# A change to a kernel

A Trainium2 kernel in Tile for eight cores. Each change is traced through the code before it is run; then its result is given, and at the end why.

## The inputs

From the reference program:

~~~python
D_MODEL = 1024
BATCH = 1
SEQ = 1024
DEPTH = 1
D_MIX = D_MODEL
M_HEADS = 4
M_DH = 96
M_W = M_HEADS * M_DH
M_CHUNK = 64
M_CONV = 4
A_HEADS = 6
A_KV = 2
A_DH = 64
A_W = A_HEADS * A_DH
A_KVW = A_KV * A_DH
WINDOW = 128
S_HEADS = 4
S_DH = 64
S_W = S_HEADS * S_DH
S_BLOCK = 128
EPS = 1e-6
SPLITS = (M_W, M_W, M_HEADS, M_HEADS, M_W,
          A_W, A_KVW, A_KVW, A_W,
          S_W, S_W, S_W, S_W)
N_IN = int(sum(SPLITS))
OFFSETS = tuple(int(o) for o in np.cumsum(SPLITS)[:-1])
kernel_name = "hymba_style_mlstm_swa_stickbreak"
_drawn_inputs = setup_float32
def setup_float32(seed: int = 0) -> dict:
    key = jax.random.key(0)
    ks = jax.random.split(key, 20)
    nrm = jax.random.normal
    f32 = jnp.float32
    d = D_MODEL
    return {
        "x": nrm(ks[0], (BATCH, SEQ, d), f32),
        "c": nrm(ks[1], (BATCH, d), f32),
        "w_mod": nrm(ks[2], (DEPTH, d, 3 * d), f32) * (0.5 * d ** -0.5),
        "b_mod": nrm(ks[3], (DEPTH, 3 * d), f32) * 0.02,
        "g_pre": 1.0 + 0.05 * nrm(ks[4], (DEPTH, d), f32),
        "g_post": 1.0 + 0.05 * nrm(ks[5], (DEPTH, d), f32),
        "w_in": nrm(ks[6], (DEPTH, d, N_IN), f32) * d ** -0.5,
        "m_conv_w": nrm(ks[7], (DEPTH, M_CONV, M_W), f32) * M_CONV ** -0.5,
        "m_conv_b": nrm(ks[8], (DEPTH, M_W), f32) * 0.02,
        "m_wq": nrm(ks[9], (DEPTH, M_HEADS, M_DH, M_DH), f32) * M_DH ** -0.5,
        "m_wk": nrm(ks[10], (DEPTH, M_HEADS, M_DH, M_DH), f32) * M_DH ** -0.5,
        "m_b_i": nrm(ks[11], (DEPTH, M_HEADS), f32) * 0.1,
        "m_b_f": 3.0 + 0.5 * nrm(ks[12], (DEPTH, M_HEADS), f32),
        "m_norm_g": 1.0 + 0.05 * nrm(ks[13], (DEPTH, M_W), f32),
        "m_skip": 1.0 + 0.05 * nrm(ks[14], (DEPTH, M_W), f32),
        "a_sinks": nrm(ks[15], (DEPTH, A_HEADS), f32) * 0.5,
        "w_out": nrm(ks[16], (DEPTH, D_MIX, d), f32) * D_MIX ** -0.5,
    }
def setup_float32(seed=0):
    import zlib
    import numpy as np
    out = dict(_drawn_inputs(seed))
    spreads = {}
    factors = {'g_post': 3.543,
     'm_conv_b': 7.75,
     'm_b_i': 200.0,
     'm_norm_g': 5.603,
     'm_skip': 8.0,
     'a_sinks': 140.601}
    for name, (base, spread) in spreads.items():
        noise = np.random.default_rng([zlib.crc32(name.encode()), seed]).standard_normal(out[name].shape)
        drawn = base * np.exp(spread * noise) if base else spread * noise
        out[name] = __import__('jax').numpy.asarray(drawn.astype(out[name].dtype))
    for name, factor in factors.items():
        out[name] = (out[name] * factor).astype(out[name].dtype)
    return out
def setup_inputs():
    return {k: jnp.asarray(v).astype(jnp.bfloat16) for k, v in setup_float32(0).items()}
~~~

## The kernel

This version passes the check below.

~~~python
import numpy as np
import ml_dtypes
import concourse.bass as bass
from concourse import masks
from concourse import mybir
from concourse.libnrt import PhysicalAddress, logical_to_physical_core_id
from concourse.kernels.custom_comms.operand import get_peer_info
BF = mybir.dt.bfloat16
F32 = mybir.dt.float32
ALU = mybir.AluOpType
ACTF = mybir.ActivationFunctionType
AX = mybir.AxisListType
CORES = ("core_a", "core_b", "hbm")
GROUPS = [list(range(8))]
EPS = 1e-6
SLOPES = [2.0 ** (-8.0 * (n + 1) / 6.0) for n in range(6)]
O_MU, O_MV, O_MI, O_MZ = 0, 384, 768, 776
O_AQ, O_AK, O_AV, O_AZ = 1160, 1544, 1672, 1800
O_SQ, O_SK, O_SV, O_SZ = 2184, 2440, 2696, 2952
def input_shard_spec():
    return {
        "w_mod": (None, CORES, None),
        "c": (None, CORES),
    }
def _peer(arm, r):
    logical = arm.logical - arm.logical % 8 + r
    d = PhysicalAddress.from_phys(logical_to_physical_core_id(logical, arm.node_id_4), node_id=arm.node_id_4)
    mask = get_peer_info(arm.pa, d).peer_dma_mask
    return d, mask, bin(mask).count("1")
def _tables():
    p = np.arange(128)
    tok = 2 * (p % 64) + p // 64
    perm = np.zeros((128, 128), np.float32)
    perm[p, tok] = 1.0
    trin = -(tok[:, None] >= tok[None, :]).astype(np.float32)
    smask = np.zeros((2, 128, 4, 128), np.float32)
    mmask = np.zeros((2, 128, 2, 128), np.float32)
    for h in range(2):
        t = 2 * p + h
        for b in range(2):
            s = 128 * b + tok
            smask[h, :, 1 - b] = np.where(s[:, None] < t[None, :], 0.0, -30000.0)
            mmask[h, :, b] = np.where(s[:, None] <= t[None, :], 0.0, -1e30)
        smask[h, :, 2] = smask[h, :, 0]
    f8 = np.ones((8, 144), np.float32)
    f8[:, 0:8] = np.eye(8)
    f8[:, 8:16] = np.triu(np.ones((8, 8)), 1)
    s2 = np.concatenate([tok, tok + 128])
    rel = (128 + tok[:, None] - s2[None, :]).astype(np.float32)
    ok = (rel >= 0) & (rel < 128)
    relt = np.zeros((2, 128, 256), np.float32)
    relt[0] = np.where(ok & (s2[None, :] >= 128), rel, 1e30)
    relt[1] = np.where(ok, rel, 1e30)
    flg = np.zeros((2, 128, 1), np.float32)
    flg[1] = 1.0
    return dict(
        trin=trin.astype(ml_dtypes.bfloat16), perm=perm, f8=f8,
        smask=smask.reshape(2, 128, 512).astype(ml_dtypes.bfloat16),
        mmask=mmask.reshape(2, 128, 256).astype(ml_dtypes.bfloat16),
        relt=relt.astype(ml_dtypes.bfloat16), flg=flg,
    )
def kernel(tc, ins, outs):
    nc = tc.nc
    V, A, P, T, SP = nc.vector, nc.scalar, nc.gpsimd, nc.tensor, nc.sync
    out = outs[0]
    tabs = {k: nc.inline_tensor(v, name="tab_" + k) for k, v in _tables().items()}
    pid = nc.partition_id()
    h = nc.snap(pid % 2, min_val=0, max_val=1)
    prv = nc.snap((pid + 7) % 8, min_val=0, max_val=7)
    nz = nc.snap((pid + 7) // 8, min_val=0, max_val=1)
    with tc.sbuf_pool(name="sb", bufs=1) as sb, tc.psum_pool(name="ps", bufs=1) as pp:
        def tile(shape, dt, name, bufs=1, tag=None):
            return sb.tile(shape, dt, name=name, tag=tag or name, bufs=bufs)
        cnt = [0]
        def pst(shape, dt=F32, tag="mm", bufs=None):
            cnt[0] += 1
            return pp.tile(shape, dt, name=f"{tag}{cnt[0]}", tag=tag, bufs=bufs or {"mm": 2, "x": 5, "acc": 1}[tag])
        def after(b, a):
            b, a = getattr(b, "ins", b), getattr(a, "ins", a)
            tc.add_manual_dep(b, a.name, mybir.DependencyInfo(mybir.DependencyClass.NoSync, mybir.DependencyReason.DATA), reason="order")
            return b
        ms = tc.manual_schedule()
        ms.__enter__()
        zer = tile([128, 128], BF, "zer")
        zer5 = tile([128, 512], BF, "zer5")
        V.memset(zer5[:], 0.0)
        V.memset(zer[:], 0.0)
        xb2 = tile([128, 2, 1024], BF, "xb2")
        rowsA = tile([32, 128], BF, "rowsA")
        ident_ = tile([128, 128], BF, "ident_")
        ident = ident_[:]
        negones_ = tile([128, 128], BF, "negones_")
        negones = negones_[:]
        V.memset(negones, -1.0)
        rowsG = tile([8, 128], BF, "rowsG")
        r8 = lambda ap: ap.rearrange("o (j p) -> (o j) p", p=128)
        ccol = tile([128, 1], BF, "ccol")
        wm = tile([128, 3072], BF, "wm")
        wmv = ins["w_mod"][0]
        trin_ = tile([128, 128], BF, "trin_")
        trin = trin_[:]
        A.dma_start(out=ccol[:], in_=ins["c"].rearrange("o p -> p o"))
        A.dma_start(out=wm[:, 0:1024], in_=wmv[:, 0:1024])
        A.dma_start(out=wm[:, 1024:2048], in_=wmv[:, 1024:2048])
        A.preload_act_table_set("silu_and_others")
        P.dma_start(out=rowsA[8:32], in_=r8(ins["b_mod"]))
        P.dma_start(out=rowsA[0:8], in_=r8(ins["g_pre"]))
        masks.make_identity(nc, ident)
        rowsB = tile([28, 96], BF, "rowsB")
        P.dma_start(out=rowsB[0:16], in_=ins["m_conv_w"][0].rearrange("k (g c) -> (k g) c", c=96))
        P.dma_start(out=rowsB[16:20], in_=ins["m_conv_b"].rearrange("o (g c) -> (o g) c", c=96))
        P.dma_start(out=rowsB[20:24], in_=ins["m_norm_g"].rearrange("o (g c) -> (o g) c", c=96))
        P.dma_start(out=rowsB[24:28], in_=ins["m_skip"].rearrange("o (g c) -> (o g) c", c=96))
        P.dma_start(out=rowsG[:], in_=r8(ins["g_post"]))
        wi = ins["w_in"][0].rearrange("(k p) c -> p k c", p=128)
        bulk = []
        def bulk_dma(o, i, depth=680000):
            size = 2 if o.dtype == BF else 4
            for n_ in o.shape:
                size *= n_
            d = SP.dma_start(out=o, in_=i)
            ahead = 0
            for d0, s0 in reversed(bulk):
                if ahead >= depth:
                    tc.add_manual_dep(d.ins, d0.ins.name, mybir.DependencyInfo(mybir.DependencyClass.Sync, mybir.DependencyReason.DATA), reason="bulk depth")
                    break
                ahead += s0
            bulk.append((d, size))
        def xload(b, who):
            xv = ins["x"][0, bass.ds(who * 128, 128)].rearrange("(t h) d -> h t d", h=2)
            for hh in range(2):
                bulk_dma(xb2[64 * hh:64 * hh + 64, b], xv[hh])
        xload(1, pid)
        xload(0, prv)
        def wload(name, c0, n, parts=2):
            w = tile([128, 8, n], BF, name)
            st = 8 // parts
            for a in range(parts):
                bulk_dma(w[:, st * a:st * a + st], wi[:, st * a:st * a + st, c0:c0 + n])
            return w
        bif = tile([128, 2, 4], BF, "bif")
        wG = wload("wG", O_MI, 8, 1)
        wS = wload("wS", O_SQ, 512, 8)
        flg = tile([128, 1], F32, "flg")
        bulk_dma(flg[:], tabs["flg"][bass.ds(nz, 1)].rearrange("o p c -> (o p) c"))
        f8 = tile([8, 144], F32, "f8")
        bulk_dma(f8[:], tabs["f8"][:, :])
        ident8, stril8, ones8 = f8[:, 0:8], f8[:, 8:16], f8[:, 16:144]
        erow = f8[:, 16:144]
        perm = tile([128, 128], F32, "perm")
        bulk_dma(perm[:], tabs["perm"][:, :])
        wMu = wload("wMu", O_MU, 384, 4)
        wqk = tile([96, 2, 4, 96], BF, "wqk")
        bulk_dma(wqk[:, 0], ins["m_wq"][0].rearrange("g d e -> d g e"))
        bulk_dma(wqk[:, 1], ins["m_wk"][0].rearrange("g d e -> d g e"))
        wMv = wload("wMn", O_MV, 384, 4)
        relt = tile([128, 256], BF, "relt")
        bulk_dma(relt[:], tabs["relt"][bass.ds(nz, 1)].rearrange("o p c -> (o p) c"))
        snk = tile([128, 6], BF, "snk")
        bulk_dma(snk[:], ins["a_sinks"][0:1, :].partition_broadcast(128).rearrange("p o f -> p (o f)"))
        mmask = tile([128, 2, 128], BF, "mmask")
        bulk_dma(mmask[:], tabs["mmask"][bass.ds(h, 1)].rearrange("o p (b t) -> (o p) b t", b=2))
        wA = wload("wA", O_AQ, 640, 4)
        wSv = wload("wSv", O_SV, 256, 2)
        bulk_dma(wm[:, 2048:3072], wmv[:, 2048:3072])
        wZm = wload("wZm", O_MZ, 384, 4)
        wZs = wload("wZs", O_SZ, 256, 2)
        wZa = wload("wZa", O_AZ, 384, 4)
        smask = tile([128, 4, 128], BF, "smask")
        bulk_dma(smask[:], tabs["smask"][bass.ds(h, 1)].rearrange("o p (b t) -> (o p) b t", b=4))
        bulk_dma(trin, tabs["trin"][:, :])
        wo = ins["w_out"][0]
        wo_as = tile([128, 5, 1024], BF, "wo_as")
        wo_m = tile([96, 4, 1024], BF, "wo_m")
        wov = wo[384:1024].rearrange("(b p) d -> p b d", p=128)
        wov2 = wo[0:384].rearrange("(g p) d -> p g d", p=96)
        for b in range(5):
            bulk_dma(wo_as[:, b:b + 1], wov[:, b:b + 1], 200000)
        for gg in range(4):
            bulk_dma(wo_m[:, gg:gg + 1], wov2[:, gg:gg + 1], 200000)
        mhalf = tile([128, 4], F32, "mhalf")
        V.memset(mhalf[:], -0.5)
        gmod = tile([128, 8], F32, "gmod")
        epsc = tile([128, 1], F32, "epsc")
        V.memset(epsc[:], EPS)
        onesr = tile([128, 128], F32, "onesr")
        V.memset(onesr[:], 1.0)
        onesb = tile([128, 128], BF, "onesb")
        V.memset(onesb[:], 1.0)
        vMs = tile([128, 8, 97], BF, "vMs")
        V.memset(vMs[:, :, 96:97], 1.0)
        moda = tile([128, 8, 16], F32, "moda")
        gMs, gMr = [tile([128, 8, 2], F32, n) for n in ("gMs", "gMr")]
        qkMs, qkMr = [tile([96, 8, 192], BF, n) for n in ("qkMs", "qkMr")]
        vMr = tile([128, 8, 97], BF, "vMr")
        qkSs, qkSr = [tile([64, 8, 192], BF, n) for n in ("qkSs", "qkSr")]
        vSs, vSr = [tile([128, 8, 40], F32, n) for n in ("vSs", "vSr")]
        ymS, ymr = [tile([96, 8, 64], BF, n) for n in ("ymS", "ymr")]
        ysS, ysr = [tile([128, 8, 64], BF, n) for n in ("ysS", "ysr")]
        shared = [moda, gMr, qkMr, vMr, qkSr, vSr, ymr, ysr]
        cc_ctx = tc.collective(replica_groups=GROUPS, shared_outs=[s_[:] for s_ in shared], sems=8)
        cc = cc_ctx.__enter__()
        def coll(k, out_ap, in_ap, **pat):
            inc = cc.remote_dma_broadcast_einops(out_ap, in_ap, remote_sem=cc.sems[k], **pat)
            trig = cc.last_trigger
            cc.wait_inc(cc.sems[k], inc, acquire=[out_ap])
            return trig
        A2A = dict(rearrange="R p S f -> S p R f")
        S = {}
        def keep_warm(n):
            if S.get("live") is not None:
                live = S["live"]
                for _ in range(n):
                    T.matmul(live, zer[:], zer5[:, 0:live.shape[1]], start=False, stop=False, skip_group_check=True)
                return
            warm = pst([128, 512], tag="acc")
            for _ in range(n):
                T.matmul(warm[:], zer[:], zer5[:], start=True, stop=True, skip_group_check=True)
        keep_warm(6)
        A.activation(ccol[:], ccol[:], ACTF.Silu)
        A.preload_act_table_set("natural_log_exp_and_others")
        tps = pst([128, 32], BF)
        T.transpose(tps[:], rowsA[:], ident[0:32, 0:32])
        colA = tile([128, 32], F32, "colA")
        V.tensor_copy(colA[:], tps[:])
        V.tensor_scalar(colA[:, 8:32], colA[:, 8:32], 0.125, None, ALU.mult)
        V.tensor_scalar(colA[:, 16:24], colA[:, 16:24], 0.125, None, ALU.add)
        mps = pst([128, 16])
        for j in range(16):
            T.matmul(mps[:, j:j + 1], wm[:, 128 * j:128 * (j + 1)], ccol[:], start=True, stop=True)
        junk = tile([128, 1024], BF, "junk")
        ssx = tile([128, 3], F32, "ssx")
        rx = tile([128, 2], F32, "rx")
        xn = tile([128, 2, 1024], BF, "xn")
        KD = 5
        xo = [pst([128, KD, 128], BF, tag="x"), pst([128, 8 - KD, 128], BF, tag="x")]
        tl = {1: [xo[k // KD][:, k % KD] for k in range(8)]}
        modm = tile([128, 16], F32, "modm")
        hT = tile([128, 8, 2, 128], BF, "hT")
        gs = tile([128, 8], F32, "gs")
        modf = tile([128, 16], F32, "modf")
        def norm1(b):
            if b == 0:
                A.activation(junk[:], xb2[:, b], ACTF.Square, accum_out=ssx[:, b:b + 1])
            else:
                A.activation(junk[:, 0:640], xb2[:, b, 0:640], ACTF.Square, accum_out=ssx[:, b:b + 1])
                V.scalar_tensor_tensor(junk[:, 640:1024], xb2[:, b, 640:1024], 1.0, xb2[:, b, 640:1024], ALU.mult, ALU.mult, accum_out=ssx[:, 2:3])
                V.tensor_tensor(ssx[:, b:b + 1], ssx[:, b:b + 1], ssx[:, 2:3], ALU.add)
            A.activation(rx[:, b:b + 1], ssx[:, b:b + 1], ACTF.Ln, bias=epsc[:], scale=1.0 / 1024)
            A.activation(rx[:, b:b + 1], rx[:, b:b + 1], ACTF.Exp, scale=-0.5)
        def norm2(b):
            V.tensor_scalar(xn[:, b], xb2[:, b], rx[:, b:b + 1], None, ALU.mult)
        def norm3(b, tiles):
            for k in range(8):
                T.transpose(tiles[k], xn[:, b, 128 * k:128 * (k + 1)], ident)
        def modulate(b, tiles, ks, act):
            for k in ks:
                if act:
                    A.activation(hT[:, k, b], tiles[k], ACTF.Identity, bias=modf[:, k:k + 1], scale=gs[:, k:k + 1])
                else:
                    V.tensor_scalar(hT[:, k, b], tiles[k], gs[:, k:k + 1], modf[:, k:k + 1], ALU.mult, ALU.add)
        V.tensor_tensor(modm[:], mps[:], colA[:, 8:24], ALU.add)
        norm1(1)
        tpb = pst([96, 28], BF)
        T.transpose(tpb[:], rowsB[:], ident[0:28, 0:28])
        tpg = pst([128, 8], BF)
        T.transpose(tpg[:], rowsG[:], ident[0:8, 0:8])
        keep_warm(2)
        cdiag = tile([96, 4, 4, 96], BF, "cdiag")
        def cdiags(gg):
            P.tensor_tensor(cdiag[:, gg], ident[0:96, 0:96].unsqueeze(1).to_broadcast([96, 4, 96]), cw[:, gg].unsqueeze(2).to_broadcast([96, 4, 96]), ALU.mult)
        coll(0, moda[:], modm[:], repeat="R p f -> S p R f")
        P.dma_start(out=bif[:, 0], in_=ins["m_b_i"][0:1, :].partition_broadcast(128).rearrange("p o f -> p (o f)"))
        P.dma_start(out=bif[:, 1], in_=ins["m_b_f"][0:1, :].partition_broadcast(128).rearrange("p o f -> p (o f)"))
        V.tensor_scalar(xn[:, 1], xb2[:, 1], rx[:, 1:2], None, ALU.mult)
        colB = tile([96, 28], F32, "colB")
        V.tensor_copy(colB[:], tpb[:])
        V.tensor_scalar(colB[:, 20:24], colB[:, 20:24], 0.5, None, ALU.mult)
        V.tensor_scalar(colB[:, 24:28], colB[:, 24:28], 0.25, None, ALU.mult)
        cw = colB[:, 0:16].rearrange("p (k g) -> p g k", k=4)
        colG = tile([128, 8], BF, "colG")
        V.tensor_copy(colG[:], tpg[:])
        norm3(1, tl[1])
        norm1(0)
        cdiags(0)
        keep_warm(5)
        V.tensor_reduce(modf[:], moda[:].rearrange("p r f -> p f r"), AX.X, ALU.add)
        V.tensor_tensor(gs[:], modf[:, 8:16], colA[:, 0:8], ALU.mult)
        modulate(1, tl[1], range(0, KD), False)
        modulate(1, tl[1], range(KD, 8), True)
        def proj(ps, lhs, rhs):
            for k in range(8):
                T.matmul(ps, lhs(k), rhs(k), start=(k == 0), stop=(k == 7))
        own = lambda k: hT[:, k, 1]
        both = lambda k: hT[:, k].rearrange("p b t -> p (b t)")
        gh = lambda ap: ap.rearrange("p (g h) f -> p g h f", h=2)
        hU = tile([128, 8, 2, 66], BF, "hU")
        def prev_t():
            xp = [pst([128, KD, 128], BF, tag="x"), pst([128, 8 - KD, 128], BF, tag="x")]
            tl[0] = [xp[k // KD][:, k % KD] for k in range(8)]
            norm3(0, tl[0])
        def g_proj():
            psg = pst([128, 8])
            proj(psg[:], own, lambda k: wG[:, k])
            gsrc = psg[:].rearrange("p (q g) -> p g q", q=2).unsqueeze(2).to_broadcast([128, 4, 2, 2])
            bsrc = bif[:].rearrange("p q g -> p g q").unsqueeze(2).to_broadcast([128, 4, 2, 2])
            V.tensor_tensor(gh(gMs[:]), gsrc, bsrc, ALU.add)
            coll(1, gMr[:], gMs[:], **A2A)
        def mv_proj():
            S["n"] = psn = pst([128, 384])
            proj(psn[:], own, lambda k: wMv[:, k])
        def mv_evict():
            A.copy(gh(vMs[:])[:, :, 0, 0:96], S["n"][:].rearrange("p (g w) -> p g w", g=4))
        def hu_own():
            V.tensor_copy(hU[:, :, :, 2:66], hT[:, :, 1].rearrange("p k (q t) -> p k q t", q=2))
        def prev_d():
            modulate(0, tl[0], range(0, KD), False)
        def prev_a():
            modulate(0, tl[0], range(KD, 8), True)
        def hu_halo():
            V.tensor_scalar(hU[:, :, :, 0:2], hT[:, :, 0].rearrange("p k (q t) -> p k q t", q=2)[:, :, :, 62:64], flg[:], None, ALU.mult)
        qkv = qkSs[:].rearrange("p (b e h) f -> p b e h f", e=2, h=2)
        def sq_proj():
            S["sq"] = psq_ = pst([128, 2, 128], tag="x")
            for b in range(2):
                proj(psq_[:, b], lambda k: wS[:, k, 128 * b:128 * b + 128], own)
        def sk_proj():
            S["sk"] = psk_ = pst([128, 2, 128], tag="x")
            for b in range(2):
                proj(psk_[:, b], lambda k: wS[:, k, 256 + 128 * b:256 + 128 * b + 128], own)
        def sq_evict():
            for e in range(2):
                rows = slice(64 * e, 64 * e + 64)
                A.copy(qkv[:, :, e, :, 128:192], S["sq"][rows].rearrange("p b (h t) -> p b h t", h=2))
        def sk_evict():
            for e in range(2):
                rows = slice(64 * e, 64 * e + 64)
                V.tensor_scalar(qkv[:, :, e, 0, 0:128], S["sk"][rows], 0.125, None, ALU.mult)
            V.tensor_copy(gh(qkSs[:])[:, :, 1, 0:128], gh(qkSs[:])[:, :, 0, 0:128])
            coll(4, qkSr[:], qkSs[:], **A2A)
        def sv_proj():
            S["sv"] = psv = pst([128, 256])
            proj(psv[:], own, lambda k: wSv[:, k])
        def sv_evict():
            A.copy(gh(vSs[:, :, 0:32].bitcast(BF)), S["sv"][:].rearrange("p (g w) -> p g w", g=4).unsqueeze(2).to_broadcast([128, 4, 2, 64]))
            coll(5, vSr[:], vSs[:], **A2A)
        def g_gate():
            gps = pst([128, 8])
            for j in range(8):
                T.matmul(gps[:, j:j + 1], wm[:, 2048 + 128 * j:2048 + 128 * (j + 1)], ccol[:], start=True, stop=True)
            V.tensor_tensor(vSs[:, :, 32:40], gps[:].unsqueeze(1).to_broadcast([128, 8, 8]), colA[:, 24:32].unsqueeze(1).to_broadcast([128, 8, 8]), ALU.add)
        NP = 4
        PW = 1024 // NP
        zts = [tile([128, 7, PW], BF, f"zt{q}", tag=("wS", "zt1", "zt2", "zt3")[q]) for q in range(NP)]
        yf = tile([8, 128], F32, "yf")
        yc = tile([8, 128], F32, "yc")
        li = tile([8, 128], F32, "li")
        nlf = tile([8, 128], F32, "nlf")
        nB = tile([8, 128], F32, "nB")
        av_ = tile([8, 128], F32, "av_")
        Mg = tile([8, 128], F32, "Mg")
        nBh = tile([8, 64], F32, "nBh")
        Mh = tile([8, 64], F32, "Mh")
        blk = tile([8, 8, 64], F32, "blk")
        msc = tile([1, 9], F32, "msc")
        mm_ = tile([8, 64], F32, "mm_")
        Mrow = tile([128, 4, 128], F32, "Mrow")
        acol = tile([128, 12], F32, "acol")
        emn = tile([128, 4], F32, "emn")
        argd = tile([128, 2, 4, 128], F32, "argd", tag="xn")
        half_t = lambda ap: ap.rearrange("r (t q) -> r q t", q=2)[:, bass.ds(h, 1), :].rearrange("r o t -> r (o t)")
        def gate0():
            S["g"] = gps = pst([8, 2, 128])
            for q in range(2):
                T.matmul(gps[:, q], gMr[:, :, q], perm[:], start=True, stop=True)
        def gate1():
            gps = S["g"]
            A.activation(yc[:], gps[:, 1], ACTF.Exp, scale=-1.0)
            A.activation(yc[:], yc[:], ACTF.Ln, bias=1.0)
            V.tensor_scalar(yf[:], gps[:, 1], -1.0, None, ALU.mult)
            V.tensor_copy(li[:], gps[:, 0])
            V.memset(msc[:, 0:1], 0.0)
        def gate2():
            V.scalar_tensor_tensor(nlf[:], yf[:], 40.0, yc[:], ALU.max, ALU.min)
            V.tensor_tensor_scan(nB[:], ones8, nlf[:], 0.0, ALU.mult, ALU.add)
            ops_ = pst([8, 1])
            T.matmul(ops_[:], stril8, nB[:, 127:128], start=True, stop=True)
            V.scalar_tensor_tensor(av_[:], nB[:], ops_[:], li[:], ALU.add, ALU.add)
            V.tensor_tensor_scan(Mg[:], ones8, av_[:], -1e30, ALU.mult, ALU.max)
            V.tensor_scalar(nBh[:], half_t(nB[:]), ops_[:], None, ALU.add)
        def gate3():
            mps1 = pst([1, 8])
            T.matmul(mps1[:], Mg[:, 127:128], ident8, start=True, stop=True)
            V.tensor_tensor_scan(msc[:, 1:9], ones8[0:1, 0:8], mps1[:], 0.0, ALU.mult, ALU.max)
        def gate4():
            mps2 = pst([8, 1])
            T.matmul(mps2[:], msc[:, 0:8], onesr[0:1, 0:1], start=True, stop=True)
            V.tensor_scalar(Mh[:], half_t(Mg[:]), mps2[:], None, ALU.max)
            V.tensor_tensor(mm_[:], Mh[:], nBh[:], ALU.subtract)
        def gate5():
            V.tensor_tensor(blk[:], Mh[:].unsqueeze(1).to_broadcast([8, 8, 64]), ident8.unsqueeze(2).to_broadcast([8, 8, 64]), ALU.mult)
            mrp = pst([128, 8, 64])
            T.matmul(mrp[:].rearrange("p r t -> p (r t)"), erow[:, 0:128], blk[:].rearrange("p r t -> p (r t)"), start=True, stop=True)
            aps = pst([128, 16])
            for q in range(2):
                T.matmul(aps[64 * q:64 * q + 64, 0:8], av_[:].rearrange("r (t q) -> r q t", q=2)[:, q], ident8, start=True, stop=True)
                T.matmul(aps[64 * q:64 * q + 64, 8:12], mm_[:], ident8.rearrange("k (i q) -> k q i", q=2)[:, q], start=True, stop=True)
            A.copy(Mrow[:].rearrange("p i t -> p (i t)"), mrp[:].rearrange("p r t -> p (r t)"))
            V.tensor_copy(acol[:], aps[:, 0:12])
            V.tensor_scalar(emn[:], acol[:, 8:12], -1.0, 40.0, ALU.mult, ALU.min)
        def gate6():
            for b in range(2):
                V.scalar_tensor_tensor(argd[:, b], Mrow[:], -1.0, mmask[:, b].unsqueeze(1).to_broadcast([128, 4, 128]), ALU.mult, ALU.add)
        uT = tile([96, 4, 3, 66], BF, "uT")
        cu = tile([96, 4, 128], BF, "cu")
        cue = tile([96, 4, 128], F32, "cue")
        U = {}
        def u_head(gg):
            if gg % 2 == 0:
                U[gg // 2] = pst([96, 2, 2, 66], tag="x")
            proj(U[gg // 2][:, gg % 2], lambda k: wMu[:, k, 96 * gg:96 * gg + 96], lambda k: hU[:, k])
        def u_evict(b):
            A.copy(uT[:, 2 * b:2 * b + 2, 0:2], U[b][:])
        def u_shift():
            V.tensor_copy(uT[:, :, 2, 0:65], uT[:, :, 0, 1:66])
        def conv(b):
            if b == 0:
                U["c"] = psc = pst([96, 4, 128])
                T.matmul(psc[:], rowsB[:], ident[0:28, 16:20].unsqueeze(2).to_broadcast([28, 4, 128]), start=True, stop=False, skip_group_check=True)
            psc = U["c"]
            for gg in (2 * b, 2 * b + 1):
                for kk in range(4):
                    o = 2 + (kk - 3) // 2
                    c = (kk + 1) % 2
                    T.matmul(psc[:, gg], cdiag[:, gg, kk], uT[:, gg, c:c + 2, o:o + 64], start=False, stop=(kk == 3), skip_group_check=True)
        def conv_act():
            A.activation(cue[:], U["c"][:], ACTF.Tanh, scale=0.5)
        def conv_fin():
            V.scalar_tensor_tensor(cu[:], cue[:], 1.0, U["c"][:], ALU.add, ALU.mult)
        def qk_mm():
            U["q"] = pst([96, 4, 128])
            U["k"] = pst([96, 4, 128])
            for gg in range(4):
                T.matmul(U["q"][:, gg], wqk[:, 0, gg], cu[:, gg], start=True, stop=True)
            for gg in range(4):
                T.matmul(U["k"][:, gg], wqk[:, 1, gg], cu[:, gg], start=True, stop=True)
        def qk_evict():
            A.activation(gh(qkMs[:])[:, :, :, 128:192], U["q"][:].rearrange("p g (h t) -> p g h t", h=2), ACTF.Identity, scale=float(0.5 * 96 ** -0.5))
        def qk_evict2():
            V.tensor_scalar(gh(qkMs[:])[:, :, 0, 0:128], U["k"][:], 0.5, None, ALU.mult)
            V.tensor_copy(gh(qkMs[:])[:, :, 1, 0:128], gh(qkMs[:])[:, :, 0, 0:128])
            coll(3, qkMr[:], qkMs[:], **A2A)
        LAY = (
            ((7, 0, 384, 128), (6, 128, 384, 128), (5, 256, 256, 256)),
            ((4, 0, 256, 256), (2, 256, 128, 256)),
            ((2, 0, 384, 128), (3, 128, 128, 384)),
            ((1, 0, 0, 512),),
            ((0, 0, 0, 512),),
        )
        OFF = {7: (0, 128), 6: (128, 128), 5: (256, 256), 4: (512, 256), 2: (768, 384), 3: (1152, 384), 1: (1536, 512), 0: (2048, 512)}
        WHERE = {}
        for b_, ent in enumerate(LAY):
            for j_, o_, c_, n_ in ent:
                WHERE.setdefault(j_, []).append((b_, o_, c_, n_))
        spb = tile([128, 2560], BF, "spb")
        atb = tile([128, 2560], BF, "atb")
        spt = {j: spb[:, o:o + n] for j, (o, n) in OFF.items()}
        att = {j: atb[:, o:o + n] for j, (o, n) in OFF.items()}
        X = {}
        accs = tile([128, 2, 512], BF, "accs")
        p76 = tile([128, 128], BF, "p76")
        vS2 = tile([128, 8, 2, 64], BF, "vS2")
        def st_z(b):
            X[b] = x_ = pst([128, 512], tag="x")
            if b == 0:
                T.matmul(x_[:], ident, smask[:].rearrange("p b t -> p (b t)"), start=True, stop=False, skip_group_check=True)
            elif b <= 2:
                T.matmul(x_[:], zer[:], zer5[:], start=True, stop=False, skip_group_check=True)
            for j, o, c, n in LAY[b]:
                T.matmul(x_[:, o:o + n], qkSr[:, j, 0:128], qkSr[:, c // 64:(c + n) // 64, 128:192], start=(b > 2), stop=False, skip_group_check=True)
                if b > 0 and c == 128 * (j // 2):
                    T.matmul(x_[:, o:o + 128], ident, smask[:, 1 - j % 2], start=False, stop=False, skip_group_check=True)
        def st_sp(b):
            A.activation(spb[:, 512 * b:512 * b + 512], X[b][:], ACTF.Softplus)
        def suffix_mm(j, lhs, rhs, c0):
            for b, o, c, n in WHERE[j]:
                lo = max(c, c0)
                if lo < c + n:
                    T.matmul(X[b][:, o + lo - c:o + n], lhs, rhs[:, lo - c0:c + n - c0], start=False, stop=False, skip_group_check=True)
        def st_t(b):
            if b == 0:
                for j in (7, 6, 5):
                    suffix_mm(j, trin, spt[j], 128 * (j // 2))
                suffix_mm(6, negones, spt[7], 384)
                suffix_mm(5, negones, p76[:], 384)
            elif b == 1:
                suffix_mm(4, trin, spt[4], 256)
                suffix_mm(4, negones, spt[5], 256)
                suffix_mm(4, negones, p76[:], 384)
            elif b == 2:
                for j in (3, 2):
                    suffix_mm(j, trin, spt[j], 128)
                    suffix_mm(j, negones, accs[:, 0, 256:512], 256)
                suffix_mm(2, negones, spt[3], 128)
            elif b == 3:
                suffix_mm(1, trin, spt[1], 0)
                suffix_mm(1, negones, accs[:, 1, 128:512], 128)
            else:
                suffix_mm(0, trin, spt[0], 0)
                suffix_mm(0, negones, accs[:, 1, 128:512], 128)
                suffix_mm(0, negones, spt[1], 0)
        def st_acc(gi):
            if gi == 0:
                V.tensor_tensor(p76[:], spt[7], spt[6], ALU.add)
            elif gi == 1:
                V.tensor_tensor(accs[:, 0, 256:512], spt[5], spt[4], ALU.add)
                V.tensor_tensor(accs[:, 0, 384:512], accs[:, 0, 384:512], p76[:], ALU.add)
            else:
                V.tensor_tensor(accs[:, 1, 128:512], spt[3], spt[2], ALU.add)
                V.tensor_tensor(accs[:, 1, 256:512], accs[:, 1, 256:512], accs[:, 0, 256:512], ALU.add)
        def st_a(b):
            A.activation(atb[:, 512 * b:512 * b + 512], X[b][:], ACTF.Exp)
        def st_v(gi):
            if gi == 0:
                S["av"] = pst([128, 512], tag="acc")
                S["live"] = S["av"][:]
                T.matmul(S["av"][:], zer[:], zer5[:], start=True, stop=False, skip_group_check=True)
            for j in ((7, 6, 5, 4), (3, 2), (1, 0))[gi]:
                T.matmul(S["av"][:, 128 * (j // 2):512], vS2[:, j].rearrange("p d c -> p (d c)"), att[j], start=False, stop=(j == 0), skip_group_check=True)
            if gi == 2:
                S["live"] = None
        def tab_sp():
            A.preload_act_table_set("softplus")
        def tab_exp():
            A.preload_act_table_set("exp_and_others")
        def vm_send():
            V.tensor_copy(gh(vMs[:])[:, :, 1, 0:96], gh(vMs[:])[:, :, 0, 0:96])
            coll(2, vMr[:], vMs[:], **A2A)
        def zt_clear(q):
            P.memset(zts[q][:], 0.0)
        def st_vdup():
            P.tensor_copy(vS2[:], vSr[:, :, 0:32].bitcast(BF).unsqueeze(2).to_broadcast([128, 8, 2, 64]))
        def st_out():
            A.activation(ysS[:].rearrange("p r t -> p (r t)"), S["av"][:], ACTF.Copy, scale=0.5)
            coll(7, ysr[:], ysS[:], **A2A)
        Pm = {}
        ssm = tile([128, 4], F32, "ssm")
        dab = tile([128, 4], F32, "dab")
        jk2 = tile([128, 4, 96], F32, "jk2")
        hn = tile([128, 4, 96], BF, "hn")
        ec = tile([128, 6], F32, "ec")
        def ml_d(j):
            S["D", j] = D = tile([128, 128], BF, f"D{j}")
            A.activation(D[:], argd[:, j % 2, j // 2], ACTF.Exp, bias=acol[:, j:j + 1])
        def ml_f(i):
            if i == 0:
                V.tensor_tensor(ec[:].rearrange("p (i b) -> p i b", b=2), acol[:, 0:6].rearrange("p (i b) -> p i b", b=2), Mrow[:, 1:4, 0:1].to_broadcast([128, 3, 2]), ALU.subtract)
                A.activation(ec[:], ec[:], ACTF.Exp)
            n = 384 - 128 * i
            S["F", i] = F = tile([128, n], F32, f"F{i}")
            A.activation(F[:], Mrow[:].rearrange("p i t -> p (i t)")[:, 512 - n:512], ACTF.Exp, bias=Mrow[:, i + 1, 0:1], scale=-1.0)
        def ml_p(j):
            i = j // 2
            c0 = 128 * i
            n = 512 - c0
            ps = pst([128, 512], tag="x")
            T.matmul(ps[:, 0:n], qkMr[:, j, 0:128], qkMr[:, c0 // 64:8, 128:192], start=True, stop=True)
            Pm[j] = tile([128, 512], BF, f"Pm{j}")
            V.tensor_tensor(Pm[j][:, c0:c0 + 128], ps[:, 0:128], S["D", j][:], ALU.mult)
            if n > 128:
                V.scalar_tensor_tensor(Pm[j][:, c0 + 128:512], ps[:, 128:n], ec[:, j:j + 1], S["F", i][:], ALU.mult, ALU.mult)
        def ml_num(i):
            if i == 0:
                S["num"] = pst([128, 4, 97], tag="acc")
                S["live"] = S["num"][:].rearrange("p i c -> p (i c)")
                T.matmul(S["live"], zer[:], zer5[:, 0:388], start=True, stop=False, skip_group_check=True)
            num = S["num"]
            for j in range(2 * i + 2):
                T.matmul(num[:, i], Pm[j][:, 128 * i:128 * i + 128], vMr[:, j], start=False, stop=(j == 2 * i + 1), skip_group_check=True)
            if i == 3:
                S["live"] = None
        def ml_norm():
            num = S["num"]
            A.activation(jk2[:], num[:, :, 0:96], ACTF.Square)
            V.tensor_reduce(ssm[:], jk2[:], AX.X, ALU.add)
        def ml_norm2():
            num = S["num"]
            V.tensor_copy(dab[:], num[:, :, 96])
            V.scalar_tensor_tensor(dab[:], dab[:], -1.0, dab[:], ALU.mult, ALU.max)
            V.tensor_tensor(dab[:], dab[:], emn[:], ALU.max)
            V.tensor_tensor(dab[:], dab[:], dab[:], ALU.mult)
            V.tensor_scalar(dab[:], dab[:], EPS, None, ALU.mult)
        def ml_norm3():
            V.scalar_tensor_tensor(ssm[:], ssm[:], 1.0 / 96, dab[:], ALU.mult, ALU.add)
            P.tensor_tensor(ssm[:], ssm[:], mhalf[:, 0:4], ALU.pow)
        def ml_out():
            V.tensor_tensor(hn[:], S["num"][:, :, 0:96], ssm[:].unsqueeze(2).to_broadcast([128, 4, 96]), ALU.mult)
        def ml_out2():
            hps = pst([96, 4, 128], BF)
            for i in range(4):
                T.transpose(hps[:, i], hn[:, i], ident)
            V.tensor_copy(ymS[:].rearrange("p r t -> p (r t)"), hps[:].rearrange("p i t -> p (i t)"))
            coll(6, ymr[:], ymS[:], **A2A)
        qA = tile([128, 3, 128], BF, "qA")
        kA = tile([128, 2, 256], BF, "kA")
        avN = tile([128, 2, 128], BF, "avN")
        snf = tile([128, 6], F32, "snf")
        Sf = tile([128, 6, 256], F32, "Sf", tag="wMu")
        mx = tile([128, 6], F32, "mx")
        sbias = tile([128, 6, 256], F32, "sbias")
        ngm = tile([128, 6], F32, "ngm")
        es = tile([128, 6], F32, "es")
        Pa = tile([128, 6, 256], BF, "Pa")
        sums = tile([128, 6], F32, "sums")
        PT = tile([128, 6, 2, 128], BF, "PT", tag="wSv")
        ya = tile([128, 3, 128], BF, "ya")
        def sw_q():
            S["swq"] = psq = pst([128, 3, 128])
            for b in range(3):
                proj(psq[:, b], lambda k: wA[:, k, 128 * b:128 * b + 128], own)
        def sw_qe():
            A.activation(qA[:], S["swq"][:], ACTF.Identity, scale=0.125)
        def sw_k():
            S["swk"] = psk = pst([128, 256])
            proj(psk[:], lambda k: wA[:, k, 384:512], both)
        def sw_ke():
            for kv in range(2):
                V.tensor_copy(kA[64 * kv:64 * kv + 64, kv], S["swk"][64 * kv:64 * kv + 64])
            for kv in range(2):
                V.tensor_copy(kA[64 - 64 * kv:128 - 64 * kv, kv], kA[64 * kv:64 * kv + 64, kv])
        def sw_v():
            S["swv"] = psav = pst([128, 2, 128])
            for b in range(2):
                proj(psav[:, b], lambda k: hT[:, k, b], lambda k: wA[:, k, 512:640])
        def sw_ve():
            A.activation(avN[:], S["swv"][:], ACTF.Copy, scale=0.5)
        def sw_s(n):
            b, e = n // 2, n % 2
            ps = pst([128, 256])
            rows = slice(64 * e, 64 * e + 64)
            T.matmul(ps[:], qA[rows, b], kA[rows, n // 3], start=True, stop=True)
            V.tensor_tensor_reduce(Sf[:, n], ps[:], sbias[:, n], 1.0, snf[:, n:n + 1], ALU.add, ALU.max, mx[:, n:n + 1])
        def sw_b(n):
            P.tensor_scalar(sbias[:, n], relt[:], float(-SLOPES[n]), None, ALU.mult)
        def sw_max0():
            V.tensor_copy(snf[:], snk[:])
        def sw_max2():
            V.tensor_scalar(ngm[:], mx[:], -1.0, None, ALU.mult)
            V.tensor_tensor(es[:], snf[:], mx[:], ALU.subtract)
        def sw_e(a):
            for n in range(3 * a, 3 * a + 3):
                A.activation(Pa[:, n], Sf[:, n], ACTF.Exp, bias=ngm[:, n:n + 1], accum_out=sums[:, n:n + 1])
            if a:
                A.activation(es[:], es[:], ACTF.Exp)
        def sw_n():
            V.tensor_tensor(sums[:], sums[:], es[:], ALU.add)
            V.reciprocal(sums[:], sums[:])
        def sw_t(b):
            S["tp", b] = tp = pst([128, 2, 2, 128], BF)
            for e in range(2):
                for kb in range(2):
                    T.transpose(tp[:, e, kb], Pa[:, 2 * b + e, 128 * kb:128 * kb + 128], ident)
        def sw_te(b):
            V.tensor_copy(PT[:, 2 * b:2 * b + 2], S["tp", b][:])
        yan = tile([128, 6, 64], BF, "yan")
        def sw_v2():
            psa = pst([128, 6, 64])
            for n in range(6):
                kv = n // 3
                for kb in range(2):
                    T.matmul(psa[:, n], PT[:, n, kb], avN[:, kb, 64 * kv:64 * kv + 64], start=(kb == 0), stop=(kb == 1))
            S["psa"] = psa
        def sw_y():
            V.tensor_tensor(yan[:], S["psa"][:], sums[:].unsqueeze(2).to_broadcast([128, 6, 64]), ALU.mult)
        def sw_o():
            S["ya"] = psb = pst([128, 3, 128], BF, tag="acc")
            for b in range(3):
                T.transpose(psb[:, b], yan[:, 2 * b:2 * b + 2].rearrange("p n d -> p (n d)"), ident)
        zM = tile([96, 4, 128], BF, "zM")
        zA = tile([128, 3, 128], BF, "zA")
        zS = tile([128, 2, 128], BF, "zS")
        skc = tile([96, 4, 128], BF, "skc")
        ngz = tile([96, 4, 128], BF, "ngz")
        skz = tile([96, 4, 128], BF, "skz")
        ym = tile([96, 4, 128], BF, "ym")
        ys = tile([128, 2, 128], BF, "ys")
        def z_proj(name, shape, w, n, m):
            S[name] = ps = pst(shape, tag="x")
            for b in range(n):
                proj(ps[:, b], lambda k: w[:, k, m * b:m * b + m], own)
        def z_act(name, shape):
            S[name, "e"] = e = tile(shape, F32, name + "e")
            A.activation(e[:], S[name][:], ACTF.Tanh, scale=0.5)
        def z_fin(name, z):
            V.scalar_tensor_tensor(z[:], S[name, "e"][:], 1.0, S[name][:], ALU.add, ALU.mult)
        def sk_pre():
            P.tensor_tensor(skc[:], cu[:], colB[:, 24:28].unsqueeze(2).to_broadcast([96, 4, 128]), ALU.mult)
        def ya_fin():
            V.tensor_tensor(ya[:], S["ya"][:], zA[:], ALU.mult)
        def emn_exp():
            A.activation(emn[:], emn[:], ACTF.Exp)
        def ym_pre():
            V.tensor_tensor(skz[:], skc[:], zM[:], ALU.mult)
            V.tensor_tensor(ngz[:], zM[:], colB[:, 20:24].unsqueeze(2).to_broadcast([96, 4, 128]), ALU.mult)
        def ym_fin():
            V.tensor_tensor(ym[:], ymr[:].rearrange("p (g h) t -> p g (h t)", h=2), ngz[:], ALU.mult)
            V.tensor_tensor(ym[:], ym[:], skz[:], ALU.add)
        def ys_fin():
            for e in range(2):
                rows = slice(64 * e, 64 * e + 64)
                yv = ysr[rows].rearrange("p (b e h) t -> p b e h t", e=2, h=2)[:, :, e]
                V.tensor_tensor(ys[rows].rearrange("p b (h t) -> p b h t", h=2), yv, zS[rows].rearrange("p b (h t) -> p b h t", h=2), ALU.mult)
        ggc = tile([128, 8], F32, "ggc")
        ggr = tile([128, 1024], F32, "ggr")
        ggd = tc.dram_tile([1024], F32, name="ggd")
        def gg_pre():
            V.tensor_reduce(gmod[:], vSr[:, :, 32:40].rearrange("p r f -> p f r"), AX.X, ALU.add)
            P.tensor_tensor(ggc[:], gmod[:], colG[:], ALU.mult)
        def gg_dma():
            SP.dma_start(out=ggd[:].rearrange("(j p) -> p j", p=128), in_=ggc[:])
            SP.dma_start(out=ggr[:], in_=ggd[:].unsqueeze(0).partition_broadcast(128).rearrange("p o f -> p (o f)"))
        fin = tile([128, 1024], BF, "fin")
        so = tile([128, 3], F32, "so")
        ro = tile([128, 1], F32, "ro")
        yg = tile([128, 1024], F32, "yg", tag="wm")
        first = [True, True]
        def o_alloc():
            S["po"] = [pst([128, 512], tag="x") for _ in range(2)]
        def out_mm(items, halves, last):
            po = S["po"]
            for half in halves:
                for n_, (l, r) in enumerate(items):
                    T.matmul(po[half][:], l, r[:, 512 * half:512 * half + 512], start=first[half], stop=(last and n_ == len(items) - 1), skip_group_check=True)
                    first[half] = False
        def o_m(halves=(0, 1), last=False):
            out_mm([(ym[:, gg], wo_m[:, gg]) for gg in range(4)], halves, last)
        def o_s(halves=(0, 1), last=False):
            out_mm([(ys[:, b], wo_as[:, 3 + b]) for b in range(2)], halves, last)
        def o_a(halves=(0, 1), last=False):
            out_mm([(ya[:, b], wo_as[:, b]) for b in range(3)], halves, last)
        def zM_proj():
            z_proj("zM", [96, 4, 128], wZm, 4, 96)
        def zS_proj():
            z_proj("zS", [128, 2, 128], wZs, 2, 128)
        def zA_proj():
            z_proj("zA", [128, 3, 128], wZa, 3, 128)
        def zM_act():
            z_act("zM", [96, 4, 128])
        def zS_act():
            z_act("zS", [128, 2, 128])
        def zA_act():
            z_act("zA", [128, 3, 128])
        def zM_fin():
            z_fin("zM", zM)
        def zS_fin():
            z_fin("zS", zS)
        def zA_fin():
            z_fin("zA", zA)
        norm2(0)
        g_proj()
        hu_own()
        cdiags(1)
        sq_proj()
        prev_t()
        prev_d()
        prev_a()
        hu_halo()
        sk_proj()
        sq_evict()
        sk_evict()
        gate0()
        gate1()
        tab_exp()
        u_head(0)
        u_head(1)
        cdiags(2)
        u_evict(0)
        gate2()
        u_head(2)
        cdiags(3)
        gate3()
        u_head(3)
        u_evict(1)
        u_shift()
        gate4()
        sw_b(0)
        sw_b(1)
        sw_b(2)
        sw_b(3)
        sw_b(4)
        sw_b(5)
        conv(0)
        conv(1)
        conv_act()
        gate5()
        mv_proj()
        mv_evict()
        conv_fin()
        qk_mm()
        qk_evict()
        qk_evict2()
        vm_send()
        sw_max0()
        gate6()
        sw_k()
        sw_ke()
        sw_q()
        sw_qe()
        ml_f(0)
        ml_d(0)
        ml_d(1)
        sw_s(0)
        sw_s(1)
        ml_f(1)
        ml_d(2)
        ml_d(3)
        sw_s(2)
        g_gate()
        sv_proj()
        sv_evict()
        sw_s(3)
        zM_proj()
        zM_act()
        sw_s(4)
        sw_s(5)
        sw_max2()
        ml_p(0)
        ml_p(1)
        zM_fin()
        ml_f(2)
        ml_d(4)
        ml_d(5)
        ml_d(6)
        ml_d(7)
        zS_proj()
        zS_act()
        ml_p(2)
        ml_p(3)
        sw_e(0)
        sw_e(1)
        zS_fin()
        ml_num(0)
        ml_num(1)
        zA_proj()
        zA_act()
        ml_p(4)
        ml_p(5)
        ml_p(6)
        ml_p(7)
        ml_num(2)
        ml_num(3)
        emn_exp()
        tab_sp()
        st_vdup()
        ml_norm2()
        ml_norm()
        ml_norm3()
        zA_fin()
        sw_n()
        st_z(0)
        st_sp(0)
        st_z(1)
        st_sp(1)
        st_z(2)
        st_sp(2)
        ml_out()
        ml_out2()
        st_z(3)
        st_sp(3)
        st_z(4)
        st_sp(4)
        tab_exp()
        sk_pre()
        ym_pre()
        st_acc(0)
        sw_v()
        sw_ve()
        sw_t(0)
        sw_te(0)
        st_t(0)
        st_t(1)
        st_a(0)
        st_acc(1)
        sw_t(1)
        sw_te(1)
        st_t(2)
        st_a(1)
        st_a(2)
        st_acc(2)
        sw_t(2)
        sw_te(2)
        st_t(3)
        st_a(3)
        st_t(4)
        st_a(4)
        sw_v2()
        sw_y()
        gg_pre()
        gg_dma()
        st_v(0)
        st_v(1)
        st_v(2)
        st_out()
        sw_o()
        zt_clear(0)
        zt_clear(1)
        zt_clear(2)
        zt_clear(3)
        ya_fin()
        ym_fin()
        o_alloc()
        keep_warm(4)
        o_m()
        o_a((0, 1))
        ys_fin()
        o_s((0,), True)
        po = S["po"]
        o_s((1,), True)
        A.activation(junk[:, 0:512], po[0][:], ACTF.Square, scale=1.0 / 32, accum_out=so[:, 0:1])
        V.tensor_scalar(so[:, 2:3], so[:, 0:1], EPS, None, ALU.add)
        V.tensor_tensor(yg[:, 0:512], po[0][:], ggr[:, 0:512], ALU.mult)
        A.activation(junk[:, 512:1024], po[1][:], ACTF.Square, scale=1.0 / 32, accum_out=so[:, 1:2])
        V.tensor_tensor(ro[:], so[:, 2:3], so[:, 1:2], ALU.add)
        P.tensor_tensor(ro[:], ro[:], mhalf[:, 0:1], ALU.pow)
        V.tensor_tensor(yg[:, 512:1024], po[1][:], ggr[:, 512:1024], ALU.mult)
        for q in range(NP):
            cs = slice(PW * q, PW * q + PW)
            V.scalar_tensor_tensor(fin[:, cs], yg[:, cs], ro[:], xb2[:, 1, cs], ALU.mult, ALU.add)
        cc_ctx.__exit__(None, None, None)
        ms.__exit__(None, None, None)
        with tc.collective(replica_groups=GROUPS, shared_outs=[z_[:] for z_ in zts], sems=NP) as cf:
            for arm in tc.SwitchCoreId([mybir.EngineType.Pool], n=128):
                r = arm.logical % 8
                if r != 0:
                    d, mask, _ = _peer(arm, 0)
                    for q in range(NP):
                        cf.remote_dma(zts[q][:, r - 1], fin[:, PW * q:PW * q + PW], remote_sem=cf.sems[q], pid=d.pnc, routing_id=d.rid, dma_engine_mask=mask)
                else:
                    cf.wait_entry_barrier(synchronizes=[])
                    total = sum(_peer(arm, q)[2] for q in range(1, 8))
                    for q in range(NP):
                        cf.wait_inc(cf.sems[q], total, acquire=[zts[q][:]])
        ov = out[0].rearrange("(r t h) d -> h t r d", r=8, h=2)
        for q in range(NP):
            cs = slice(PW * q, PW * q + PW)
            if q % 2 == 0:
                cs2 = slice(PW * q, PW * q + 2 * PW)
                SP.dma_start(out=ov[0][:, 0, cs2], in_=fin[0:64, cs2])
                A.dma_start(out=ov[1][:, 0, cs2], in_=fin[64:128, cs2])
            SP.dma_start(out=ov[0][:, 1:8, cs], in_=zts[q][0:64])
            A.dma_start(out=ov[1][:, 1:8, cs], in_=zts[q][64:128])
~~~

## The check

Each version is built for the chip and then run in the instruction-level simulator with its race detector on. The run must end, and the outputs must be finite and agree with the reference within bounds. A version can fail by a data race, a semaphore race, a deadlock, NaN or inf, wrong values, a read of memory that it has not written, or a refusal by the build. The simulator fills memory that was never written with NaN and refuses most reads of bytes that still belong to an earlier tile. Tile gives a tile its slot at its first write; tiles of one tag take their slots in the order in which the code first writes them, while other ready work may be reordered; a deadlock over slots is found when the kernel is built.

## Change 1, to the kernel above

~~~diff
--- before.py
+++ after.py
@@ -399,9 +399,9 @@
             V.tensor_tensor(mm_[:], Mh[:], nBh[:], ALU.subtract)
         def gate5():
             V.tensor_tensor(blk[:], Mh[:].unsqueeze(1).to_broadcast([8, 8, 64]), ident8.unsqueeze(2).to_broadcast([8, 8, 64]), ALU.mult)
-            mrp = pst([128, 8, 64])
+            mrp = pst([128, 8, 64], tag="x")
             T.matmul(mrp[:].rearrange("p r t -> p (r t)"), erow[:, 0:128], blk[:].rearrange("p r t -> p (r t)"), start=True, stop=True)
-            aps = pst([128, 16])
+            aps = pst([128, 16], tag="x")
             for q in range(2):
                 T.matmul(aps[64 * q:64 * q + 64, 0:8], av_[:].rearrange("r (t q) -> r q t", q=2)[:, q], ident8, start=True, stop=True)
                 T.matmul(aps[64 * q:64 * q + 64, 8:12], mm_[:], ident8.rearrange("k (i q) -> k q i", q=2)[:, q], start=True, stop=True)
@@ -438,8 +438,8 @@
         def conv_fin():
             V.scalar_tensor_tensor(cu[:], cue[:], 1.0, U["c"][:], ALU.add, ALU.mult)
         def qk_mm():
-            U["q"] = pst([96, 4, 128])
-            U["k"] = pst([96, 4, 128])
+            U["q"] = pst([96, 4, 128], tag="x")
+            U["k"] = pst([96, 4, 128], tag="x")
             for gg in range(4):
                 T.matmul(U["q"][:, gg], wqk[:, 0, gg], cu[:, gg], start=True, stop=True)
             for gg in range(4):
@@ -627,7 +627,7 @@
             for kv in range(2):
                 V.tensor_copy(kA[64 * kv:64 * kv + 64, kv], S["swk"][64 * kv:64 * kv + 64])
             for kv in range(2):
-                V.tensor_copy(kA[64 - 64 * kv:128 - 64 * kv, kv], kA[64 * kv:64 * kv + 64, kv])
+                P.tensor_copy(kA[64 - 64 * kv:128 - 64 * kv, kv], kA[64 * kv:64 * kv + 64, kv])
         def sw_v():
             S["swv"] = psav = pst([128, 2, 128])
             for b in range(2):
@@ -700,8 +700,8 @@
         def emn_exp():
             A.activation(emn[:], emn[:], ACTF.Exp)
         def ym_pre():
-            V.tensor_tensor(skz[:], skc[:], zM[:], ALU.mult)
-            V.tensor_tensor(ngz[:], zM[:], colB[:, 20:24].unsqueeze(2).to_broadcast([96, 4, 128]), ALU.mult)
+            P.tensor_tensor(skz[:], skc[:], zM[:], ALU.mult)
+            P.tensor_tensor(ngz[:], zM[:], colB[:, 20:24].unsqueeze(2).to_broadcast([96, 4, 128]), ALU.mult)
         def ym_fin():
             V.tensor_tensor(ym[:], ymr[:].rearrange("p (g h) t -> p g (h t)", h=2), ngz[:], ALU.mult)
             V.tensor_tensor(ym[:], ym[:], skz[:], ALU.add)
~~~

### Trace

1. Hunks in order.
   - `gate5`: `mrp` and `aps` move from PSUM tag "mm" (2 bufs) to "x" (5 bufs).
   - `qk_mm`: `U["q"]` and `U["k"]` move from "mm" to "x".
   - `sw_ke`: the two partition-moving copies inside `kA` go from `V` to `P`.
   - `ym_pre`: the two multiplies writing `skz` and `ngz` go from `V` to `P`.
   - No shape, semaphore or index changes.

2. PSUM space. `mrp` [128, 8, 64] F32 is 512 × 4 = 2048 bytes per partition, one bank. `aps` is 64 bytes, and `U["q"]` and `U["k"]` are 4·128·4 = 2048 bytes each. The "x" slots already hold [128, 512] F32, so the slot size stays one bank. The pool stays at 2 + 5 + 1 = 8 banks, exactly the eight that the chip has.

3. Is there a slot cycle on "x"? The tiles in order of first write, numbered:
   - 1, 2: `xo`; 3: `sq`; 4, 5: `xp`; 6: `sk`; 7, 8: `U[0]`, `U[1]`; 9, 10: `mrp`, `aps`; 11, 12: q, k.
   - 13: zM; 14, 15: `ml_p(0)`, `ml_p(1)`; 16: zS; 17, 18: `ml_p(2)`, `ml_p(3)`; 19: zA; 20–23: `ml_p(4)` to `ml_p(7)`; 24–28: `st_z(0)` to `st_z(4)`; 29, 30: `po`.

   In the strictest reading, tile n waits for the last reader of tile n−5.
   - 6 waits for 1 and 7 for 2: `modulate(1, ...)` is written long before.
   - 8 waits for 3: `sq_evict()` stands before `u_head(2)`.
   - 9 and 10 wait for 4 and 5: `prev_d()` and `prev_a()` are earlier.
   - 11 waits for 6: `sk_evict()` is earlier. 12 waits for 7: `u_evict(0)` is earlier.
   - 13 waits for 8: `u_evict(1)` is earlier.

   Every new tile waits only for a reader written before it.

4. The later trips on "x".
   - 14 and 15 wait for 9 and 10, which `A.copy(Mrow...)` and `V.tensor_copy(acol[:], aps[:, 0:12])` read inside `gate5`.
   - 16 waits for q, read by `qk_evict`; 17 waits for k, read by `qk_evict2`.
   - 18 waits for zM, whose last reader `zM_fin()` stands before `ml_p(2)`.
   - 19 and 20 wait for `ml_p(0)` and `ml_p(1)`, evicted inside their own functions.
   - 21 waits for zS, and `zS_fin()` comes before `zA_proj()`.
   - 24 waits for zA, and `zA_fin()` comes before `st_z(0)`.
   - 29 and 30 wait for `X[0]` and `X[1]`, last read by `st_a(0)` and `st_a(1)`, before `o_alloc()`.

   No forward wait exists anywhere along the list.

5. Does removing four tiles from "mm" harm the rest of that tag? Around the change the order is now `mps2`, `U["c"]`, n, `swk`, `swq`, then the `sw_s` tiles. `U["c"]` stays live until `conv_fin`. The tile n takes the other slot, freed by `V.tensor_scalar(Mh[:], ..., mps2[:], ...)` and earlier readers. `swk` takes the slot of `U["c"]`, and `conv_fin()` is written before `sw_k()`. `swq` takes the slot of n, and `mv_evict()` is earlier. With `U["c"]` live, `gate5` formerly needed its two tiles beside it in a two-slot tag, so pressure on "mm" only falls.

6. Written bits and stale bytes in the moved tiles. `mrp` is written by one `start=True` matmul over all 512 columns. `aps` has, for q = 0 and 1, columns 0:8 and 8:12 on partitions 64q to 64q+63; the reader takes `aps[:, 0:12]`, all of it written. Each of those four matmuls is a complete group, so a later clear of the bits in the bank loses no partial sum. `U["q"]` and `U["k"]` have four `start=True` matmuls each, covering 4 × 128 columns on 96 partitions, and the readers use exactly that. The earlier contents of the "x" slots are never added to or read.

7. Do the moved tiles bring a bank conflict? Each is alone in its bank while live. ScalarE reads `mrp` while TensorE may write `aps`: different banks. ScalarE reads q and VectorE reads k: different banks. Reuse waits on the tile's release, which depends on every accessor, so no two engines meet in one bank.

8. `sw_ke` on GpSimd. Both operands are slices of `kA`, an SBUF bf16 tile, so the PSUM ban of the Trainium skill's GPSIMD page is not touched; the copies out of `S["swk"]`, which is PSUM, stay on `V`. For kv = 0: source partitions 0–63, destination 64–127, plane 0. For kv = 1: source 64–127, destination 0–63, plane 1. The starts 0 and 64 lie on quadrant boundaries, 64 partitions each, and dim 0 steps one row. Is a shifted copy legal when "core *k* owns partitions [16k, 16k+15]"? That text describes the split of the work; the skill states no rule that input and output must start at one partition. This stays a residual doubt, since none of the printed `P` compute instructions shifts partitions.

9. Ordering of these copies. The sources are written by `V`, so Tile puts a semaphore between. The two copies touch different planes: kv = 0 reads and writes plane 0 only, kv = 1 plane 1 only. So the hazard of the Trainium skill's GPSIMD page, a Pool instruction reading partitions that another core wrote in the preceding one, does not arise between them. `sw_s(n)` reads `kA[rows, n // 3]` on TensorE and gets a wait on Pool where it reads a half that `P` wrote (n = 1 and n = 4). Every half is written: `kA` plane 0 rows 0–63 by `V` and 64–127 by `P`; plane 1 the reverse.

10. `ym_pre` on GpSimd. `skc`, `zM`, `skz` and `ngz` are bf16 [96, 4, 128] in SBUF, and `colB[:, 20:24]` is F32 broadcast with stride 0. The neighbour `sk_pre` already has this very form on `P`: bf16 times broadcast F32 into bf16. Does `skz` read `skc` stale, the preceding Pool output? All operands start at partition 0, so each core reads back its own partitions, and the dependence is tracked by Tile besides. `zM` comes from `zM_fin`, far earlier. `colB[:, 20:24]` is scaled early on `V`. The readers are in `ym_fin` on `V`, which then waits on Pool.

11. Can the Pool queue lock up? The `kA` copies wait for `sw_k`, which needs `hT`, `wA` and an "mm" slot, none of which comes from a later Pool instruction. `ym_pre` waits for `sk_pre` and `zM_fin`, both earlier in the code. Later Pool work, `gg_pre`, `zt_clear` and the final `pow`, feeds nothing that these wait for. If collective triggers or waits sit on Pool, every core runs the same order, and no send that is written earlier needs these results.

12. Values: the same products rounded to bf16 and plain copies; no arithmetic changes beyond the engine. The riskiest access is the partition-moving `P.tensor_copy(kA[64 - 64 * kv:...])`, closed for data by the separate planes and the tracked dependence, with its legality resting on SBUF operands at starts 0 and 64. The slot lists close without a forward wait. The forecast is that the version should pass.

Verdict before the run: it passes the check (chance of passing: 87 in 100).

### Result

The version passed the check.

## Why change 1 passed

A near version deadlocked:

~~~text
concourse.bass_interp.DeadlockException: Deadlock detected!
Tile mm25_655 (needed by I-656, InstMatmult from kernel.py::403) is waiting for a slot of tag 'mm' of pool 'ps' (bufs=2); all of that tag's slots are held by mm23_644, mm24_645.
If the tiles on a line above must be live at the same time, raise bufs= for their tag or give some of them another tag.
Core 0, ins I-658, InstMatmult from kernel.py::406 deadlocked waiting for instruction I-656, InstMatmult from kernel.py::403 to start in instruction I-658
Core 0, ins I-659, InstMatmult from kernel.py::407 deadlocked waiting for instruction I-656, InstMatmult from kernel.py::403 to start in instruction I-659
[cut]
~~~

From that version to this one:

~~~diff
--- before.py
+++ after.py
@@ -400,7 +400,7 @@
         def gate5():
             V.tensor_tensor(blk[:], Mh[:].unsqueeze(1).to_broadcast([8, 8, 64]), ident8.unsqueeze(2).to_broadcast([8, 8, 64]), ALU.mult)
-            mrp = pst([128, 8, 64])
+            mrp = pst([128, 8, 64], tag="x")
             T.matmul(mrp[:].rearrange("p r t -> p (r t)"), erow[:, 0:128], blk[:].rearrange("p r t -> p (r t)"), start=True, stop=True)
-            aps = pst([128, 16])
+            aps = pst([128, 16], tag="x")
             for q in range(2):
                 T.matmul(aps[64 * q:64 * q + 64, 0:8], av_[:].rearrange("r (t q) -> r q t", q=2)[:, q], ident8, start=True, stop=True)
@@ -439,6 +439,6 @@
             V.scalar_tensor_tensor(cu[:], cue[:], 1.0, U["c"][:], ALU.add, ALU.mult)
         def qk_mm():
-            U["q"] = pst([96, 4, 128])
-            U["k"] = pst([96, 4, 128])
+            U["q"] = pst([96, 4, 128], tag="x")
+            U["k"] = pst([96, 4, 128], tag="x")
             for gg in range(4):
                 T.matmul(U["q"][:, gg], wqk[:, 0, gg], cu[:, gg], start=True, stop=True)
@@ -793,9 +793,9 @@
         conv(1)
         conv_act()
+        gate5()
         mv_proj()
         mv_evict()
         conv_fin()
         qk_mm()
-        gate5()
         qk_evict()
         qk_evict2()
~~~

The place most likely to break was the order of PSUM slots around `gate5` and `qk_mm`. In the near version `qk_mm()` came before `gate5()`, with all four tiles in "mm" (`bufs=2`). Counting the `pst` calls there makes `mm23` and `mm24` the q and k tiles and `mm25` `mrp`. The message says `mm23` and `mm24` hold every slot while the `mrp` matmul, I-656, waits.

Their readers, `qk_evict` on ScalarE and `qk_evict2` on VectorE, stood after `gate5`. `A.copy(Mrow...)` waits for `mrp` and `V.tensor_copy(acol[:], aps[:, 0:12])` for `aps`, both in front of those readers, so neither slot could be freed. The message names the held slots; the cycle through those two engines' order is read from the code.

Now `gate5()` precedes `qk_mm()`, and all four tiles use "x" (5 slots). In step 3's strictest reading `mrp` and `aps` follow the `xp` pair, read by `prev_d` and `prev_a`; q and k follow `sk` and `U[0]`, read by `sk_evict` and `u_evict(0)`. Every such reader is written earlier.

The starting kernel kept "mm" and was protected by order alone: `mrp` used the slot beside `U["c"]`, `A.copy` freed it for `aps`, and q and k came later. The new tags with the late order: not run.

The trace in hindsight. The forecast was right. Steps 3 and 4 decided it: they list thirty "x" tiles in order of first write and find that each waits only for a reader written before it. Recounted, the list and its distance of five hold. Step 5 covers the tiles left in "mm" around the change. The pass settles, for build and simulator, step 8's open doubt over the legality of the partition-moving `P.tensor_copy`; on a chip: not run. No step's finding depended on left-out lines; step 11 only supposed where collective work sits.

To carry over. When PSUM tiles change tag or their users are reordered under a manual schedule, list that tag's tiles in order of first write and check that the reader freeing each slot is not queued behind an instruction that waits for the slot's next tile.
